# A change to a kernel

A Trainium2 kernel in raw Bass. Each change is traced through the code before it is run; then its result is given, and at the end why.

## The inputs

From the reference program:

~~~python
D_MODEL = 1024
BATCH = 1
SEQ = 256
DEPTH = 1
N_HEADS = 8
HEAD_DIM = 64
ATTN_WIDTH = N_HEADS * HEAD_DIM
ROPE_THETA = 10000.0
MOBA_BLOCK = 256
MOBA_TOPK = 3
Q_CHUNK = 64
SSM_GROUP_SIZE = 16
SSM_GROUPS = 32
SSM_WIDTH = SSM_GROUPS * SSM_GROUP_SIZE
SSM_STATE = 64
DT_MIN = 0.001
DT_MAX = 0.1
IN_WIDTH = SSM_WIDTH + 3 * ATTN_WIDTH + 2 * D_MODEL
N_EXPERTS = 32
TOP_K = 4
D_FF = D_MODEL
SWIGLU_ALPHA = 1.702
SWIGLU_LIMIT = 7.0
MOE_BLOCK = 128
NORM_EPS = 1e-6
NEG_INF = -1e30
DEPTH_2 = 2
NEG_INF_2 = -1e30
TINY = 1e-30
D_FF_2 = 2816
Q_BLOCK = 128
MLA_HEADS = 8
MLA_NOPE = 64
MLA_ROPE = 32
MLA_V = 64
MLA_Q_LORA = 256
MLA_KV_LORA = 128
GLA_HEADS = 4
GLA_DK = 64
GLA_DV = 128
GLA_GATE_RANK = 16
GLA_GATE_TAU = 16.0
GLA_CHUNK = 64
NSA_HEADS = 16
NSA_KV_GROUPS = 4
NSA_HEAD_DIM = 64
NSA_CMP_LEN = 32
NSA_CMP_STRIDE = 16
NSA_CMP_HIDDEN = 128
NSA_SEL_LEN = 64
NSA_TOP_N = 16
NSA_WINDOW = 512
NSA_Q_BLOCK = 64
NSA_FORCE_SCORE = 1e4
HY_IN = sum(HY_SPLITS)
def setup_inputs(seed=0):
    out = dict(first_inputs(seed))
    for name, value in second_inputs(seed + 1).items():
        if name != "x":
            out[name + "_2"] = value
    return out
def setup_inputs(seed=0):
    import zlib
    import numpy as np
    out = dict(_drawn_inputs(seed))
    spreads = {}
    factors = {'ffn_post_g': 3.179,
     'ssm_lam_re': 200.0,
     'b_gate': 8.0,
     'b_up': 8.0,
     'b_down': 8.0,
     'ffn_norm_2': 3.745,
     'mix_norm_2': 3.271,
     'mla_q_norm_2': 8.0,
     'mla_kv_norm_2': 8.0,
     'gla_b_a_2': 3.35,
     'gla_out_norm_2': 7.688,
     'nsa_pos_k_2': 21.42,
     'final_norm_2': 22.846,
     'nsa_pos_v_2': 23.142,
     'ssm_c_re': 4.657}
    for name, (base, spread) in spreads.items():
        noise = np.random.default_rng([zlib.crc32(name.encode()), seed]).standard_normal(out[name].shape)
        drawn = base * np.exp(spread * noise) if base else spread * noise
        out[name] = jnp.asarray(drawn.astype(out[name].dtype))
    for name, factor in factors.items():
        out[name] = (out[name] * factor).astype(out[name].dtype)
    return out
~~~

## The kernel

This version passes the check below. Parts that the changes do not touch are left out, as marked.

~~~python
from contextlib import ExitStack
import numpy as np
import concourse.bass as bass
from concourse import mybir
F32 = mybir.dt.float32
F32R = mybir.dt.float32r
BF16 = mybir.dt.bfloat16
I32 = mybir.dt.int32
ALU = mybir.AluOpType
ACT = mybir.ActivationFunctionType
AX_X = mybir.AxisListType.X
P = 128
S = 256
TT = S // P
D = 1024
KT = D // P
# ... lines 17 to 21 left out
DFF = 1024
# ... lines 23 to 26 left out
STEP_WIDTH = 2 * STEP_GATE + STEP_TILES * D
MOE_SLOTS = 64
MOE_STEPS = 2
MOE_COLS = 512
MOE_PIECE = 4096
# ... lines 32 to 49 left out
HEADS, HD = 8, 64
# ... lines 51 to 90 left out
SIGNALS = """small_loaded step_dve step_act step_pool
 cond_loaded x_loaded cond_sig cond_ready ada_ready ada_rows ada_landed1 ada_landed2 qkv_landed qkv_half gcol_ready gcol_done wide_ready wide_read
# ... lines 93 to 100 left out
 moe_bias moe_head
# ... lines 102 to 116 left out
    def wait(self, at=None):
# ... lines 118 to 125 left out
class Batch:
    def __init__(self, q, k, v, out, low=None, first=True, last=True, gate=None, cmp=None):
        self.q, self.k, self.v, self.out, self.low, self.first, self.last, self.gate, self.cmp = q, k, v, out, low, first, last, gate, cmp
# ... lines 129 to 181 left out
    before = list(order)
# ... lines 183 to 262 left out
    r, bank = k["ada_r"][:, g, :], k["ps"][(4, 0, 1)[g]]
    bias, gain = (k["ring"][it.slot][:, at + i * 512:at + (i + 1) * 512] for i in range(2))
    dve.wait_ge(s["ada_ready"], 3 + KT * g)
    vs.mark(dve.tensor_tensor(r, bank, bias, ALU.add))
    vs.wait()
    plus, times = (((64, 128), None), (None, (0, 64)), ((0, 64), (64, 128)))[g]
    if plus:
        lo, hi = plus
        vs.mark(dve.scalar_tensor_tensor(out=r[lo:hi, :], in0=r[lo:hi, :], scalar=1.0, in1=gain[lo:hi, :], op0=ALU.add, op1=ALU.mult))
    if times:
        lo, hi = times
        vs.mark(dve.tensor_tensor(r[lo:hi, :], r[lo:hi, :], gain[lo:hi, :], ALU.mult))
    vs.wait()
    dve.drain().then_inc(s["ada_rows"], 1)
def ada_columns_tensor(k, pe):
    s = k["sig"]
    pe.wait_ge(s["ada_rows"], 1)
    for c in range(4):
        mm = pe.matmul(k["ps"][6][:, 4 * c:4 * c + 4], k["ada_r"][:, 0, c * P:(c + 1) * P], con(k, "ident")[:, 0:P:32], start=True, stop=True)
    mm.then_inc(s["gcol_ready"], 1)
def ada_columns_vector(k, dve):
    s = k["sig"]
    dve.wait_ge(s["gcol_ready"], 1)
    dve.tensor_copy(k["gcol"][:, :], k["ps"][6][:, 0:16]).then_inc(s["gcol_done"], 1)
def modulation(k, kt):
    at = 4 * (kt % 4) + kt // 4
# ... lines 289 to 295 stand in the diff
    pe.wait_ge(s["ada_rows"], g + 2)
    if i == 1:
        pe.wait_ge(s["wide_read"], 1)
    sel = con(k, "ident")[:, 32 * c:32 * c + 1].to_broadcast([P, P])
    pe.matmul(k["ps"][wide_bank(i)][:, :], sel, k["ada_r"][:, g + 1, :], start=True, stop=True).then_inc(s["wide_ready"], 1)
def ada_wide_scalar(k, act, i):
    s = k["sig"]
    g, c = WIDE_ROWS[i]
    at = (2 + 2 * g) * D + c * 512
    act.wait_ge(s["wide_ready"], i + 1)
    act.activation(k["rows"][:, at:at + 512], k["ps"][wide_bank(i)][:, :], ACT.Copy).then_inc(s["wide_read"], 1)
def angles_vector(k, dve):
    s = k["sig"]
    vs = k["vs"]
    vs.mark(dve.tensor_copy(k["posf"][:, :], k["posi"][:, :]))
    vs.wait()
    ang, turns, tmp = k["rope"][:, 0, :], k["rope"][:, 1, :], k["rope"][:, 2, :]
    for name, col, freq, w in ANGLES:
        lo, hi = ANGLE_AT[name]
        vs.mark(dve.tensor_scalar(ang[:, lo:hi], con(k, freq), k["posf"][:, col:col + 1], None, ALU.mult))
    vs.wait()
    reduce_angle(dve, vs, ang, turns)
    fold_quarter(dve, vs, ang, tmp, turns)
    dve.drain().then_inc(s["angles_ready"], 1)
def reduce_angle(dve, vs, ang, turns):
# ... lines 321 to 341 left out
def norm_stats_scalar(k, act, i):
    s = k["sig"]
    for t in range(TT):
        act.wait_ge(s["x_ready"], 2 * i + t + 1)
        act.activation(k["xn"][:, t, :], k["x"][:, t, :], ACT.Square, accum_out=k["ss"][:, t:t + 1]).then_inc(s["sumsq"], 1)
# ... lines 347 to 350 left out
def stream_squares_scalar(k, act, i):
    s = k["sig"]
    for t in range(TT):
        act.wait_ge(s["x_ready"], stream_at(i) + 3 + t)
        act.activation(k["xn"][:, t, :], k["x"][:, t, :], ACT.Square, accum_out=k["ss"][:, t:t + 1]).then_inc(s["sumsq"], 1)
    act.wait_ge(s["meansq"], i + 1)
    act.activation(k["ss"][:, 2:4], k["ss"][:, 2:4], ACT.Sqrt).then_inc(s["root"], 1)
def token_scale_vector(k, dve, i, squared=False):
    s, vs = k["sig"], k["vs"]
    dve.wait_ge(s["sumsq"], 2 * i + 2)
    dve.tensor_scalar(k["ss"][:, 2:4], k["ss"][:, 0:2], 1.0 / D, EPS, ALU.mult, ALU.add).then_inc(s["meansq"], 1)
# ... lines 362 to 418 left out
def norm_rows_vector(k, dve, i):
# ... lines 420 to 422 left out
    dve.tensor_scalar(k["ss"][:, 2:4], k["ss"][:, 0:2], 1.0 / D, EPS, ALU.mult, ALU.add).then_inc(s["meansq"], 1)
# ... lines 424 to 426 left out
    for t in range(TT):
        dve.tensor_scalar(k["xn"][:, t, :], k["x"][:, t, :], k["ss"][:, 4 + t:5 + t], None, ALU.mult).then_inc(s["xn_ready"], 1)
# ... lines 429 to 446 left out
def norm_turn_tensor(k, pe, i):
    s = k["sig"]
    pe.wait_ge(s["xn_ready"], 2 * i + 2)
    for b in range(4):
        for kk in range(2):
            for t in range(TT):
                kt = 2 * b + kk
                mm = pe.transpose(k["ps"][b][:, (kk * 2 + t) * P:(kk * 2 + t + 1) * P], k["xn"][:, t, kt * P:(kt + 1) * P], con(k, "ident"))
# ... lines 455 to 686 left out
def angles_of(k, q):
    if q == 1:
        scratch = k["rows"][:, 0:2 * D]
# ... lines 690 to 768 left out
def ssm_tensor(k, pe):
# ... lines 770 to 814 left out
    for j in range(SSM_TILES):
# ... lines 816 to 821 left out
        if 11 <= j < 13:
            ada_wide_tensor(k, pe, j - 11)
# ... lines 824 to 855 left out
def rows_turn_tensor(k, pe, jobs):
    s = k["sig"]
    pe.wait_ge(s["rows_dve"], 2)
    pe.wait_ge(s["wide_read"], 2)
# ... lines 860 to 909 left out
def out_bank(k, u, single):
    return k["ps"][6] if single else k["ps"][6 + u.pair % 2]
def attend_tensor(k, pe, batches, out_free=None, between=None, after=None, fill=None, single=False):
    s = k["sig"]
    fill = fill or {}
    mask, ident = k["mask_b"][:, 0, :], k["mask_b"][:, 1, :]
    def masks(u, banks):
        ends = [[banks[side][:, lo + keys - P:lo + keys] for side in range(2)] for lo, keys in ((0, P), (P, S))]
        if u.q(0, 0).shape[0] == HD:
            for end in ends:
                for half in range(2):
                    for side in range(2):
                        rows = slice(HD * side, HD * (side + 1))
                        mm = pe.matmul(end[side][:, HD * half:HD * (half + 1)], k["mask_h"][rows, half, :], ident[rows, rows], start=False, stop=True, skip_group_check=True)
# ... lines 924 to 942 left out
    def weigh(u):
        pe.wait_ge(s["pT_copied"], u.n + 1)
        if single and u.pair - u.first_pair >= 1:
            pe.wait_ge(s["o_copied"], u.pair)
        elif u.first and u.pair - u.first_pair >= 2:
# ... lines 948 to 950 left out
        elif u.first and out_free is not None:
            pe.wait_ge(*out_free)
        o = out_bank(k, u, single)
        end = u.last and u.cmp is None
        for side in range(2):
            pe.matmul(o[HD * side:HD * (side + 1), 0:S], u.v(side, 0), k["probT"][:, u.n % 2, side, 0:S], start=u.first, stop=False)
# ... lines 957 to 966 left out
    for n, u in enumerate(batches):
        if n + 2 < len(batches):
            if ("score", n + 2) in fill:
                fill["score", n + 2]()
            score(batches[n + 2])
        if ("turn", n) in fill:
            fill["turn", n]()
# ... lines 974 to 976 left out
        if after is not None and n in after:
            after[n]()
    if "weigh" in fill:
        fill["weigh"]()
    weigh(batches[-1])
def attend_vector(k, dve, batches, ending=None, fill=None, between=None):
# ... lines 983 to 1011 left out
    for n, u in enumerate(batches):
        normalise(u)
        if fill is not None and n in fill:
            fill[n]()
# ... lines 1016 to 1025 left out
def attend_scalar(k, act, batches, ending=None, single=False):
# ... lines 1027 to 1040 left out
    def out(u):
        act.wait_ge(s["o_ready"], u.pair + 1)
        act.activation(u.out, out_bank(k, u, single)[:, 0:S], ACT.Copy).then_inc(s["o_copied"], 1)
# ... lines 1044 to 1071 left out
def nsa_batches(k):
    out = []
    for h in range(0, NSA_H, 2):
        g, at = h // (NSA_H // NSA_G), 3 * h
        for br, (kT, v) in enumerate(((k["ksT"], k["nkv"]), (k["kwT"], k["nwv"]))):
            quad = 32 * (h // 2 % 4)
            out.append(Batch(
# ... lines 1079 to 1081 left out
                out=k["cat_hi"][:, h // 2, :], low=k["cat_lo"][:, h // 2, :], first=br == 0, last=br == 1,
# ... lines 1083 to 1118 left out
def rows_split_high(k, act, name, rows):
    act.activation(k[name + "_hi"][:, :, :], rows, ACT.Copy).then_inc(k["sig"]["in_w_hi"], 1)
def rows_split_low(k, dve, name, rows):
    s = k["sig"]
    dve.wait_ge(s["in_w_hi"], MERGE_AT[name])
    low_part(dve, k[name + "_lo"][:, :, :], rows, k[name + "_hi"][:, :, :]).then_inc(s["in_w_lo"], 1)
# ... lines 1125 to 1135 left out
def merge_part_tensor(k, pe, p):
    s = k["sig"]
    i, r = divmod(p, 3)
    rows = "m" if r < 2 else ("ys", "ya")[i % 2]
    if r == 0 and i >= 2:
        pe.wait_ge(s["merged"], 2 * i - 2)
    if p == 9:
        pe.wait_ge(s["heads_T_act"], 4)
        pe.wait_ge(s["heads_T_dve"], 4)
    if p == 2:
        pe.wait_ge(s["o_copied"], 4)
    merge_split_ready(k, pe, "hT" if r < 2 else rows)
    merge_split_ready(k, pe, p)
    hi, lo = merge_high(k, p), merge_low(k, p)
    for kk in range(4):
        kt = 4 * (r % 2) + kk if r < 2 else kk
        w = [part[:, kk * 512:(kk + 1) * 512] for part in (hi, lo)]
        for t in range(TT):
            if p < 2 and t == 0:
                if p == 1:
                    pe.matmul(k["ps"][merge_bank(0, 0, 0)][:, :], k["m_hi"][:, kt, 0:P], w[1], start=False, stop=kk == 3)
                continue
            h = [k[f"{rows}_{part}"][:, kt, t * P:(t + 1) * P] for part in ("hi", "lo")]
            mm = split_product(pe, k["ps"][merge_bank(i, r // 2, t)][:, :], h, w, kt == 0, kk == 3 and r > 0)
    mm.then_inc(s["merge_ready"], 1)
def first_gate_tensor(k, pe, p, rows, low):
    s = k["sig"]
    pe.wait_ge(s["in_w_hi"], MERGE_AT[p])
    if rows == "m_lo":
        pe.wait_ge(s["in_w_lo"], MERGE_AT["hT"])
# ... lines 1166 to 1172 stand in the diff
def first_gate_fill(k, pe):
    def lows():
        for p in range(2):
            first_gate_tensor(k, pe, p, "m_lo", False)
    return {
        ("turn", 0): lambda: first_gate_tensor(k, pe, 0, "m_hi", False),
        ("score", 3): lambda: first_gate_tensor(k, pe, 1, "m_hi", False),
        ("turn", 3): lows,
        "weigh": lambda: first_gate_tensor(k, pe, 0, "m_hi", True)}
def merge_turn_tensor(k, pe, c):
    s = k["sig"]
    pe.wait_ge(s["merged"], 4 * c + 4)
    for b in range(2):
        for kk in range(2):
            for t in range(TT):
                lo = (4 * c + 2 * b + kk) * P
                mm = pe.transpose(k["ps"][b][:, (2 * kk + t) * P:(2 * kk + t + 1) * P], k["xn"][:, t, lo:lo + P], con(k, "ident"))
        mm.then_inc(s["heads_T"], 1)
def merge_turned_scalar(k, act, c):
    s = k["sig"]
    for b in range(2):
        act.wait_ge(s["heads_T"], 4 + 2 * c + b + 1)
        for kk in range(2):
            ins = act.activation(cat_part(k, 0, 4 * c + 2 * b + kk), k["ps"][b][:, kk * S:(kk + 1) * S], ACT.Copy)
        ins.then_inc(s["heads_T_act"], 1)
# ... lines 1198 to 1212 left out
def merge_gated_vector(k, dve, i):
# ... lines 1214 to 1216 left out
    for t in range(TT):
        dve.wait_ge(s["merge_sig"], 2 * i + t + 1)
        m, branch = k["msig"][:, t, :], k["ps"][merge_bank(i, 1, t)][:, :]
        row = k["xn"][:, t, c * 512:(c + 1) * 512]
# ... lines 1221 to 1375 left out
def post_norm_vector(k, dve, src, done, base, row):
    s, vs = k["sig"], k["vs"]
    def gained(u):
        half, t = divmod(u, 2)
        dve.wait_ge(done, u + 1)
        g = k["rows"][:, row * D + half * 512:row * D + (half + 1) * 512]
        vs.mark(dve.tensor_tensor(k["xn"][:, t, half * 512:(half + 1) * 512], src(half, t), g, ALU.mult))
    for u in range(3):
        gained(u)
    dve.wait_ge(done, 4)
    vs.mark(dve.tensor_tensor(k["ss"][:, 0:2], k["ss4"][:, :, 0], k["ss4"][:, :, 1], ALU.add))
    vs.wait()
    dve.tensor_scalar(k["ss"][:, 2:4], k["ss"][:, 0:2], 1.0 / D, EPS, ALU.mult, ALU.add).then_inc(s["post_mean"], 1)
    gained(3)
    dve.wait_ge(s["post_root"], base + 1)
    vs.mark(dve.reciprocal(k["ss"][:, 4:6], k["ss"][:, 2:4]))
    vs.wait()
    for t in range(TT):
        dve.scalar_tensor_tensor(out=k["x"][:, t, :], in0=k["xn"][:, t, :], scalar=k["ss"][:, 4 + t:5 + t], in1=k["x"][:, t, :], op0=ALU.mult, op1=ALU.add).then_inc(s["x_ready"], 1)
def moe_norm_scalar(k, act):
    s = k["sig"]
    for u in range(4):
        t, half = divmod(u, 2)
        act.wait_ge(s["moe_done"], u + 1)
        act.activation(k["junk"][:, :], k["total"][:, t, half * 512:(half + 1) * 512], ACT.Square, accum_out=k["ss4"][:, t, half:half + 1]).then_inc(s["post_square"], 1)
        act.wait_ge(s["post_square"], 4 + u + 1)
    act.wait_ge(s["post_mean"], 2)
    act.activation(k["ss"][:, 2:4], k["ss"][:, 2:4], ACT.Sqrt).then_inc(s["post_root"], 1)
def moe_norm_vector(k, dve):
    s, vs = k["sig"], k["vs"]
    def cols(half):
        return slice(half * 512, (half + 1) * 512)
    def gained(t, half):
        dve.wait_ge(s["moe_done"], 2 * t + half + 1)
# ... lines 1410 to 1415 stand in the diff
    vs.mark(dve.tensor_tensor(k["ss"][:, 0:2], k["ss4"][:, :, 0], k["ss4"][:, :, 1], ALU.add))
    vs.wait()
    dve.tensor_scalar(k["ss"][:, 2:4], k["ss"][:, 0:2], 1.0 / D, EPS, ALU.mult, ALU.add).then_inc(s["post_mean"], 1)
    gained(0, 1)
    dve.wait_ge(s["post_root"], 2)
    vs.mark(dve.reciprocal(k["ss"][:, 4:6], k["ss"][:, 2:4]))
    vs.wait()
    added(0, 0)
    added(1, 0)
    gained(1, 1)
    vs.wait()
    added(0, 1)
    added(1, 1)
class Unit:
    def __init__(self, n, p, at, width):
        self.n, self.p, self.at, self.width, self.light = n, p, at, width, width == 32
        self.first = self.last = None
class Event:
    def __init__(self, v, unit, i):
        self.v, self.unit, self.i = v, unit, i
        self.gate_parts = ((0, 2), (1, 3)) if unit.light else ((2 * i,), (2 * i + 1,))
        self.down_parts = (4, 5) if unit.light else (4 + i,)
        self.turn_at = self.down_at = v + 1
        self.begins, self.ends = i == 0, unit.light or i == 1
MOE_SECOND = 2
# ... lines 1441 to 1461 left out
def moe_plan():
    units, events, plan = [], [], []
    for a in range(MOE_SWEEPS):
        new, done = len(units), len(events)
        for p, kind in enumerate(MOE_KINDS):
# ... lines 1467 to 1471 left out
            for u, i in order:
                e = Event(len(events), u, i)
                u.first, u.last = e.v if e.begins else u.first, e.v
# ... lines 1475 to 1486 left out
def moe_stream():
# ... lines 1488 to 1497 left out
    first = [piece for piece in out if piece[:2] == (0, 0)]
    return first + [piece for piece in out if piece not in first], last
# ... lines 1500 to 1548 left out
def router_stats_scalar(k, act):
    s = k["sig"]
    for t in range(TT):
        act.wait_ge(s["x_ready"], 2 + t + 1)
        act.activation(k["xn"][:, t, :], k["x"][:, t, :], ACT.Square, accum_out=k["ss"][:, t:t + 1]).then_inc(s["sumsq"], 1)
# ... lines 1554 to 1560 left out
def router_stats_vector(k, dve):
# ... lines 1562 to 1572 left out
    dve.tensor_scalar(k["ss"][:, 2:4], k["ss"][:, 0:2], 1.0 / D, EPS, ALU.mult, ALU.add).then_inc(s["meansq"], 1)
# ... lines 1574 to 1579 left out
    u = MOE_PLAN[0].units[0]
    for t in range(TT):
        ins = dve.tensor_scalar(k["ones"][:, t, 0:MOE_SLOTS], con(k, "time", u.at, u.at + MOE_SLOTS), k["place"][:, t, FIRST_EXPERT:FIRST_EXPERT + 1],
                                k["ss"][:, 4 + t:5 + t], ALU.is_equal, ALU.mult)
    ins.then_inc(k["sig"]["moe_ones"], 1)
def router_tensor(k, pe):
    s = k["sig"]
    for t in range(TT):
        pe.wait_ge(s["x_ready"], 2 + t + 1)
        if t == 1:
            pe.wait_ge(s["gcol_done"], 4)
        for b in range(2):
            for kk in range(4):
                kt = 4 * b + kk
                mm = pe.transpose(k["ps"][2 * t + b][:, kk * P:(kk + 1) * P], k["x"][:, t, kt * P:(kt + 1) * P], con(k, "ident"))
            mm.then_inc(s["xT_ready"], 1)
    pe.wait_ge(s["gcol_done"], 3)
    for t in range(TT):
        pe.wait_ge(s["hT_act"], 2 + t + 1)
        pe.wait_ge(s["hT_dve"], 2 + t + 1)
        for kt in range(KT):
            c = kt % 4
            mm = pe.matmul(k["ps"][4 + t][32 * c:32 * c + 32, 0:P], k["wr"][:, kt * E:(kt + 1) * E], k["hT"][:, kt, t * P:(t + 1) * P], start=kt < 4, stop=kt >= 4)
        mm.then_inc(s["router_pe"], 1)
    for t in range(TT):
# ... lines 1605 to 1610 stand in the diff
        pe.matmul(bank[:, 2 * E:3 * E], k["one_row"][:, :], k["chosen"][:, t, :], start=t == 0, stop=t == TT - 1)
    for t in range(TT):
        for j in range(3):
            mm = pe.matmul(k["ps"][7][j * E:(j + 1) * E, 0:1], k["chosen"][:, t, :], k["one_row"][:, 0:1], start=t == 0, stop=t == TT - 1)
    mm.then_inc(s["router_pe"], 1)
    bank = k["ps"][5]
    pe.matmul(bank[:, 0:E], con(k, "before"), k["chosen"][:, 0, :], start=True, stop=True)
    pe.matmul(bank[:, E:2 * E], con(k, "before"), k["chosen"][:, 1, :], start=True, stop=False)
    pe.matmul(bank[:, E:2 * E], k["one_row"][:, :], k["chosen"][:, 0, :], start=False, stop=True).then_inc(s["router_pe"], 1)
    pe.wait_ge(s["router_dve"], ROUTER_DVE["keys_ready"])
    pe.matmul(k["ps"][7][0:1, E:2 * E], con(k, "expert")[0:E, :], k["perm"][0:E, :], start=True, stop=True)
# ... lines 1622 to 1627 stand in the diff
            mm = pe.transpose(k["ps"][3][0:E, (2 * kind + t) * P:(2 * kind + t + 1) * P], rows[:, t, :], con(k, "ident"))
    mm.then_inc(s["router_pe"], 1)
def sort_sums_tensor(k, pe):
    s = k["sig"]
    pe.wait_ge(s["router_dve"], ROUTER_DVE["weights_T_done"])
    for kind in range(2):
        for t in range(TT):
            mm = pe.matmul(k["ps"][2][:, (2 * kind + t) * E:(2 * kind + t + 1) * E], k["wT"][0:E, kind, t * P:(t + 1) * P], k["perm"][0:E, :], start=True, stop=True)
    mm.then_inc(s["router_pe"], 1)
def bias_tensor(k, pe):
    s = k["sig"]
    pe.wait_ge(s["bias_loaded"], 64)
    for t in range(TT):
        for half in range(2):
            mm = pe.matmul(k["ps"][6 - 2 * t + half][:, :], k["wT"][0:E, 1, t * P:(t + 1) * P], k["b_down"][0:E, half * 512:(half + 1) * 512], start=True, stop=True)
        mm.then_inc(s["y_init"], 1)
def router_vector(k, dve):
    s, vs = k["sig"], k["vs"]
    dve.wait_ge(s["router_pe"], ROUTER_PE["router_ready"])
    lg = k["logits"]
    dve.wait_ge(s["gcol_done"], 4)
    vs.wait()
    for t in range(TT):
        vs.mark(dve.scalar_tensor_tensor(out=lg[:, t, :], in0=k["ps"][6][:, t * E:(t + 1) * E], scalar=k["ss"][:, 4 + t:5 + t], in1=k["router_c"][:, :], op0=ALU.mult, op1=ALU.add))
    vs.wait()
# ... lines 1653 to 1683 left out
        vs.mark(dve.scalar_tensor_tensor(out=k["place"][:, t, :], in0=k["ps"][5][:, t * E:(t + 1) * E], scalar=1.0, in1=k["chosen"][:, t, :], op0=ALU.add, op1=ALU.mult))
# ... lines 1685 to 1687 left out
    vs.mark(dve.tensor_scalar(k["place"][:, :, :], k["place"][:, :, :], 1.0, None, ALU.subtract))
# ... lines 1689 to 1711 left out
def bias_split_vector(k, dve):
# ... lines 1713 to 1715 left out
    b, r, parts = k["b_gu"], k["b_rest"], k["b_parts"]
# ... lines 1717 to 1725 left out
    dve.tensor_copy(parts[hi, :], r[hi, :]).then_inc(s["moe_bias"], 1)
# ... lines 1727 to 1812 left out
def moe_tensor(k, pe, sweep, part="whole"):
    s = k["sig"]
    plan = MOE_PLAN[sweep]
    def gate_up(e, between):
# ... lines 1817 to 1836 left out
        if v == 0:
            pe.wait_ge(s["moe_bias"], 1)
# ... lines 1839 to 1848 left out
    def down(e):
# ... lines 1850 to 1857 left out
        for f in range(4):
# ... lines 1859 to 1864 left out
            for c, piece in enumerate(w):
                lo = j * P + (32 * (2 * c + h) if u.light else MOE_SLOTS * h)
                hid = k["moe_hT"][v % 4][:, lo:lo + u.width]
                for half in range(2):
                    at = f * D + half * 512
# ... lines 1870 to 2018 left out
def moe_scalar(k, act, sweep, part="whole", ends=False):
# ... lines 2020 to 2022 left out
    def gathered(g):
        q = max(g - 1, 0)
        lo, hi = gather_columns(g)
        if q >= 2:
            act.wait_ge(s["moe_gu"], units[2 * (q - 1)].first)
# ... lines 2028 to 2077 left out
def moe_ahead(k, sp, n):
    a, p, j = MOE_STREAM[n]
    sp.dma_start(k["pieces"][n][:, :], k["src"]["moe"][MOE_PIECES * FIRST_EXPERT + j, :, :]).then_inc(k["moe_landed"][n], 16)
# ... lines 2081 to 2120 left out
def ffn_tensor(k, pe, q, nxt=None):
# ... lines 2122 to 2167 left out
    def down(m):
# ... lines 2169 to 2174 left out
        def product(ff, t, half):
            acts = [ffn_acts(k, part, m)[:, ff, t * P:(t + 1) * P] for part in ("act_hi", "act_lo")]
            at = ff * D + half * 512
# ... lines 2178 to 2324 left out
def final_vector(k, dve):
    s, vs = k["sig"], k["vs"]
    dve.wait_ge(s["late_loaded"], 48)
    def gained(u):
# ... lines 2329 to 2331 left out
        vs.mark(dve.tensor_tensor(k["xn"][:, t, cols], k["x"][:, t, cols], k["final_row"][:, cols], ALU.mult))
    def mean(t):
# ... lines 2334 to 2336 left out
        dve.tensor_scalar(k["ss"][:, 2 + t:3 + t], k["ss"][:, t:t + 1], 1.0 / D, EPS, ALU.mult, ALU.add).then_inc(s["meansq"], 1)
    def finish(t):
# ... lines 2339 to 2341 left out
        dve.tensor_scalar(k["xn"][:, t, :], k["xn"][:, t, :], k["ss"][:, 4 + t:5 + t], None, ALU.mult).then_inc(s["xn_ready"], 1)
# ... lines 2343 to 2460 left out
def mla_turn_jobs(k):
    jobs, reads = [], []
    for b in range(4):
        for rows, dst in ((k["mq"], k["mqT"][0:MLA_QK, 2 * b:2 * b + 2, :].rearrange("p a b -> p (a b)")), (k["mk"], k["mkT"][b][0:MLA_QK, :])):
            jobs.append([(rows[:, t, h * MLA_QK:(h + 1) * MLA_QK], MLA_QK, ((h - 2 * b) * 2 + t) * P) for h in (2 * b, 2 * b + 1) for t in range(TT)])
            reads.append((dst, MLA_QK, 2 * S, *([MLA_QK ** -0.5] if rows is k["mq"] else [])))
# ... lines 2467 to 2672 left out
def nsa_query_rows(k, eng, steps, t, done, tmp):
    cos, sin = angle(k, k["cos"], f"b{t}"), angle(k, k["sin"], f"b{t}")
    rope_rotate(eng, steps, k["xn"][:, t, :].rearrange("p (h x) -> p h x", h=NSA_H), k["nq"][:, t, :].rearrange("p (h x) -> p h x", h=NSA_H),
                NSA_H, HD // 2, cos, sin, tmp)
    eng.drain().then_inc(done, 1)
def nsa_key_rows(k, eng, steps, t, w, done, tmp):
    cos, sin = angle(k, k["cos"], f"b{t}"), angle(k, k["sin"], f"b{t}")
    kd = k["kd"][:, t, w, :, :, :]
    rows = (k["nkv"], k["nwv"])[w]
    rope_rotate(eng, steps, kd[:, :, 0, :], rows[:, t, 0:NSA_G * HD].rearrange("p (h x) -> p h x", h=NSA_G), NSA_G, HD // 2, cos, sin, tmp)
# ... lines 2683 to 2689 left out
def nsa_turn_jobs(k):
# ... lines 2691 to 2696 left out
    four(lambda c, t: k["xn"][:, t, c * P:(c + 1) * P], k["nqT"], 8, HD ** -0.5)
# ... lines 2698 to 2850 left out
def program(nc, src, out):
    ctx = ExitStack()
    with ctx:
# ... lines 2854 to 2863 left out
        def place(stack, name, shape, dt=F32):
            t = stack.enter_context(nc.sbuf_tensor(name, shape, dt))
            k[name] = t
            return t
        a = ExitStack()
        front = [place(a, f"piece{i}", [P, MOE_PIECE]) for i in (3, 5, 6, 7, 4)]
        place(a, "b_parts", [P, 4 * DFF // 2], BF16)
# ... lines 2871 to 2881 left out
        behind = place(ctx, "behind_ring", [P, 5 * MOE_PIECE + DFF - 3 * SLOT])
        place(ctx, "x", [P, TT, D])
# ... lines 2884 to 2892 left out
        place(ctx, "xn", [P, TT, D])
# ... lines 2894 to 2937 left out
        place(one, "rows", [P, 6 * D])
        k["qk"] = k["rows"][:, 0:2 * D].rearrange("p (t d) -> p t d", t=TT)
# ... lines 2940 to 2957 left out
        place(a, "table", [P, 4, 2, SSM_Q, S])
        place(a, "ssm_r", [P, 2, 2, 2, S])
        a.close()
        tables = [k["table"][:, q, :, :, :].rearrange("p a b c -> p (a b c)") for q in range(4)]
        k["tmp_dve_mix"], k["tmp_pool"] = (tables[q].rearrange("p (a b) -> p a b", a=4) for q in range(2))
        k["ssm_sig"] = tables[2][:, 0:1024].rearrange("p (a b) -> p a b", a=2)
        a = ExitStack()
        merge_rooms.append(place(a, "merge_room2", [P, 2048], F32R)[:, :])
        place(a, "ya_lo", [P, 4, S], F32R)
        merge_rooms.append(place(a, "merge_room3", [P, 2048], F32R)[:, :])
        place(a, "ys_hi", [P, 4, S], F32R)
        a.close()
        k["merge_rooms"] = merge_rooms
        a = ExitStack()
        place(a, "qkT", [P, 8, S])
        place(a, "yaT", [P, 4, S])
        place(a, "prob", [P, 2, 2, 3 * P])
        place(a, "probT", [P, 2, 2, 3 * P])
        place(a, "msig", [P, 2, 512])
        place(a, "cat0", [P, 2, 4, S], F32R)
        place(a, "ya_hi", [P, 4, S], F32R)
        k["qT"], k["kT"] = k["qkT"][:, 0:4, :], k["qkT"][:, 4:8, :]
        a.close()
        mix.close()
        first = dict(k)
# ... lines 2983 to 2990 stand in the diff
        k["b_down"] = k["xeT"][:, 1, :, :].rearrange("p a b -> p (a b)")
        for name in ("logits", "wexp", "chosen", "place", "over", "level"):
            place(moe, name, [P, TT, E])
        place(moe, "wr", [P, KT * E])
        k["moe_hT"] = [work[:, 1280:1536], work[:, 1536:1792], k["moe_hT_2"][:, :], k["wr"][:, :]]
        place(moe, "cum", [P, TT * E])
        place(moe, "router_c", [P, E])
        place(moe, "top8", [P, TT, 8])
        for name in ("keys", "perm", "most"):
            place(moe, name, [P, E])
        place(moe, "perm_b", [P, E], BF16)
        place(moe, "counts", [P, 4])
        place(moe, "order", [P, E], I32)
        place(moe, "crowded", [P, 1], I32)
        k["moe_gate"], k["moe_sg"], k["moe_up"] = work[:, 0:256], work[:, 256:512], work[:, 512:768]
        k["junk_row"] = work[:, 0:1024]
        k["moe_h"] = work[:, 768:1280].rearrange("p (a b) -> p a b", a=2)
        k["y_sb"], k["shareT"] = work[:, 1792:2304], work[:, 2304:2560]
        k["lgT"] = work[:, 512:768]
        k["wT"] = k["y_sb"].rearrange("p (a b) -> p a b", a=2)
        k["pieces"] = over_mix + [front[0], front[4]] + front[1:4] + [over_rows]
        k["total"] = k["hT"][:, :, :].rearrange("p a b -> p (a b)").rearrange("p (t d) -> p t d", t=TT)
        moe.close()
        one.close()
        k["ring"] = first["ring"] = ring
        first.update({n: k[n] for n in ("b_down", "b_gu", "b_rest", "b_parts", "logits", "wexp", "wT", "chosen", "place", "over", "level", "cum", "top8", "keys", "wr", "router_c", "lgT",
# ... lines 3017 to 3057 left out
        second["rsig"], second["rsig2"] = k["xn"][:, :, 0:512], k["xn"][:, :, 512:1024]
# ... lines 3059 to 3077 left out
        f = first
# ... lines 3079 to 3085 left out
        moba, mla, nsa = moba_batches(f), mla_batches(second), nsa_batches(third)
        qk_jobs = [[(k["xn"][:, t, (2 * b + c) * P:(2 * b + c + 1) * P], P, (2 * c + t) * P) for c in range(2) for t in range(TT)] for b in range(4)]
        qk_reads = [(f["qkT"][:, 2 * b:2 * b + 2, :].rearrange("p a b -> p (a b)"), P, 2 * S, *([HD ** -0.5] if b < 2 else [])) for b in range(4)]
        qkv_dst = [f["qk"][:, :, 0:512], f["qk"][:, :, 512:1024], f["v"]]
        mix_bank = lambda half, t: k["ps"][4 + 2 * half + t][:, :]
        @block.sync
        def _(sp):
            def stream(items):
                for it in items:
                    if it.free is not None:
                        sp.wait_ge(*it.free)
                    name, i = it.src
                    if isinstance(it, Part):
                        sp.dma_start(k["ring"][it.slot][:, it.at:it.at + it.width], src[name][i, :, it.lo:it.lo + it.width]).then_inc(it.sem, 16)
                        continue
                    sp.dma_start(k["ring"][it.slot][:, 0:it.width], src[name][i, :, 0:it.width]).then_inc(k["landed"][it.slot], 16)
            s = k["sig"]
            sp.dma_start(f["cond"][:, 2 * KT:3 * KT], src["c"]).then_inc(s["cond_loaded"], 16)
            sp.dma_start(k["posi"][:, :], src["pos"]).then_inc(s["small_loaded"], 16)
            sp.dma_start(k["consts"][:, :], src["consts"]).then_inc(s["small_loaded"], 16)
            sp.dma_start(k["params"][:, :], src["params"]).then_inc(s["small_loaded"], 16)
            sp.dma_start(k["x"][:, :, :], src["x"].rearrange("o (t p) d -> p (o t) d", p=P)).then_inc(s["x_loaded"], 16)
            stream(before)
            sp.wait_ge(s["merge_ready"], 12)
            for j in range(3):
# ... lines 3111 to 3120 stand in the diff
            sp.dma_start(f["b_down"][0:E, :], src["b_down"]).then_inc(s["bias_loaded"], 16)
            sweeps_sync(f, sp)
            stream(after)
            sp.wait_ge(s["out_ready"], 12)
            sp.dma_start(k["final_row"][:, :], src["final_norm"]).then_inc(s["late_loaded"], 16)
            for t in range(TT):
                sp.wait_ge(k["sig"]["xn_ready"], 2 * 8 + t + 1)
                sp.dma_start(out.rearrange("o (t p) d -> p (o t) d", p=P)[:, t, :], k["xn"][:, t, :]).then_inc(k["sig"]["stored"], 16)
            sp.wait_ge(k["sig"]["stored"], 16 * TT)
        @block.scalar
        def _(act):
            s = k["sig"]
            for each in (k, f, second, third):
                each["acs"] = Steps(act, s["step_act"]) if each is k else k["acs"]
            cond_scalar(f, act)
            act.wait_ge(s["small_loaded"], 48)
            ssm_prep_scalar(f, act, 0)
            act.wait_ge(s["x_loaded"], 16)
            act.drain().then_inc(s["x_ready"], 2)
            norm_stats_scalar(k, act, 0)
            ssm_prep_scalar(f, act, 1)
            ssm_turns_scalar(f, act, 0)
            angles_scalar(f, act)
            ssm_turns_scalar(f, act, 1)
            ssm_trig_scalar(f, act, 0)
            ssm_trig_scalar(f, act, 1)
            ssm_turns_scalar(f, act, 2)
            ssm_turns_scalar(f, act, 3)
            first_norm_scalar(f, act)
            ssm_trig_scalar(f, act, 2)
            act.wait_ge(s["proj_ready"], 1)
            act.activation(f["uT"][:, 0:2, :].rearrange("p a b -> p (a b)"), k["ps"][0][:, :], ACT.Copy).then_inc(s["proj_act"], 1)
            ssm_trig_scalar(f, act, 3)
            act.wait_ge(s["proj_ready"], 2)
            act.activation(f["uT"][:, 2:4, :].rearrange("p a b -> p (a b)"), k["ps"][1][:, :], ACT.Copy).then_inc(s["proj_dve"], 1)
            rows_read_scalar(f, act, qkv_dst, 0)
            gelu_scalar(f, act, 0)
            rows_read_scalar(f, act, qkv_dst, 1)
            gelu_scalar(f, act, 1)
            for i in range(2):
                ada_wide_scalar(f, act, i)
            rows_read_scalar(f, act, qkv_dst, 2)
            gelu_scalar(f, act, 2)
            gelu_scalar(f, act, 3)
            act.activation(f["m_hi"][:, :, :], k["hT"][:, :, :], ACT.Copy).then_inc(s["in_w_hi"], 1)
            glu_scalar(f, act)
# ... lines 3167 to 3180 stand in the diff
            ffn_weights_high(k, act, 0, 0, 0)
            ffn_scalar(k, act, 0, gain["ffn", 0], lambda: in_weights_high(second, act, HY_IN, 0, 0))
            for half in range(2):
                ffn_norm_scalar(second, act, 3, gain["mix", 0], half)
            in_weights_high(second, act, HY_IN, 0, 1)
            in_weights_high(second, act, HY_IN, 1, 0)
            stream_squares_scalar(k, act, 3)
            in_weights_high(second, act, HY_IN, 1, 1)
            hy_read(second, act, 0, 0)
            for t in range(TT):
                lora_squares_scalar(second, act, t)
            lora_root_scalar(second, act)
            hy_read(second, act, 0, 1)
            turned_copy(second, act, True, lora_rows(second, 0)[1], 4, HY_T + 2)
            turned_copy(second, act, True, lora_rows(second, 2)[1], 6, HY_T + 4)
            in_weights_high(second, act, HY_IN, 2, 0)
            gla_soft_scalar(second, act)
            in_weights_high(second, act, HY_IN, 2, 1)
            lora_read(second, act, 0, 0)
            gla_exp_scalar(second, act)
            hy_read(second, act, 0, 2)
            in_weights_high(second, act, HY_IN, 3, 0)
            lora_read(second, act, 0, 1)
            in_weights_high(second, act, HY_IN, 3, 1)
            turned_copy(second, act, True, gla_heads(second, 1)[1], 5, HY_T + 6)
# ... lines 3206 to 3247 left out
        def _(dve):
# ... lines 3249 to 3259 left out
            ssm_mix_vector(f, dve)
            ada_vector(f, dve, 0)
            ada_columns_vector(f, dve)
            first_norm_vector(f, dve)
            ssm_mix_ends_vector(f, dve)
            dve.drain().then_inc(s["ssm_prep_dve"], 1)
            ssm_angles(f, dve, 2)
            k["vs"].mark(dve.tensor_copy(k["mask_b"][:, 0, :], con(k, "causal")))
            k["vs"].mark(dve.tensor_copy(k["mask_b"][:, 1, :], con(k, "ident")))
            k["vs"].mark(dve.tensor_copy(k["mask_h"][:, :, :].rearrange("p a b -> p (a b)"), con(k, "causal_keys")))
            ssm_angles(f, dve, 3)
            ssm_first_vector(f, dve)
            ssm_vector(f, dve, range(0, 11))
            ada_vector(f, dve, 1)
            ssm_vector(f, dve, range(11, 16))
            ada_vector(f, dve, 2)
            ssm_skip(f, dve, 3)
            for t in range(TT):
                dve.wait_ge(*((s["proj_act"], 3) if t == 0 else (s["proj_dve"], 3)))
                rope_rotate(dve, k["vs"], k["xn"][:, t, :].rearrange("p (h x) -> p h x", h=16), f["qk"][:, t, :].rearrange("p (h x) -> p h x", h=16), 16, 32,
                            angle(k, k["cos"], f"a{t}"), angle(k, k["sin"], f"a{t}"), f["tmp_dve_mix"])
                dve.drain().then_inc(s["rows_dve"], 1)
            ssm_gate_vector(f, dve, 0)
            turn_read(f, dve, qk_reads, 0, 1)
            ssm_gate_vector(f, dve, 1)
            attend_vector(f, dve, moba, fill={1: lambda: stream_split_low(f, dve), 2: lambda: merge_split_low(f, dve, 0)})
            merge_vector(f, dve)
            bias_split_vector(f, dve)
            post_norm_vector(f, dve, mix_bank, s["post_square"], 0, 2)
            router_stats_vector(f, dve)
            router_vector(f, dve)
            sort_vector(f, dve)
            sweeps_vector(f, dve)
            moe_norm_vector(f, dve)
            ffn_weights_low(k, dve, 0, 0, 0)
            ffn_vector(k, dve, 0, gain["ffn", 0])
            in_weights_low(second, dve, HY_IN, 0, 0)
            for u in range(3):
                ffn_add_vector(k, dve, 0, u)
            ffn_norm_vector(second, dve, 3, gain["mix", 0], 0)
            ffn_add_vector(k, dve, 0, 3)
            ffn_norm_vector(second, dve, 3, gain["mix", 0], 1)
            in_weights_low(second, dve, HY_IN, 0, 1)
            in_weights_low(second, dve, HY_IN, 1, 0)
            token_scale_vector(k, dve, 3)
            in_weights_low(second, dve, HY_IN, 1, 1)
            hy_read(second, dve, 1, 0)
            lora_norm_vector(second, dve)
            turned_copy(second, dve, False, rank_rows(second)[1], 7, HY_T + 1)
            turned_copy(second, dve, False, lora_rows(second, 1)[1], 5, HY_T + 3)
            gla_gate_vector(second, dve)
            in_weights_low(second, dve, HY_IN, 2, 0)
            hy_read(second, dve, 1, 1)
            in_weights_low(second, dve, HY_IN, 2, 1)
            for t in range(TT):
                lora_read(second, dve, 1, t)
# ... lines 3316 to 3332 left out
            attend_vector(second, dve, mla, lambda: gla_turned_vector(second, dve), fill={0: lambda: gla_out_vector(second, dve)},
# ... lines 3334 to 3373 left out
            nsa_key_rows(third, dve, k["vs"], 1, 1, s["rows_dve"], k["tmp_dve"])
            nsa_turn_read(third, dve, 9, 1)
            attend_vector(third, dve, nsa)
            out_weights_low(third, dve, NSA_OUT, 1)
            for u in range(2):
                out_add_vector(third, dve, 8, u)
            ffn_weights_low(k, dve, 3, 0, 0)
            out_add_vector(third, dve, 8, 2)
            ffn_weights_low(k, dve, 3, 0, 1)
            ffn_norm_vector(k, dve, 7, gain["ffn", 3], 0)
            out_add_vector(third, dve, 8, 3)
            ffn_vector(k, dve, 3, gain["ffn", 3])
            final_vector(k, dve)
        @block.tensor
        def _(pe):
            s = k["sig"]
            for name, ahead in (("down_done", 2),):
                pe.drain().then_inc(s[name], ahead)
            norm_turn_tensor(k, pe, 0)
            pe.wait_ge(s["cond_ready"], 1)
            for j in range(3):
                ada_tensor(f, pe, j)
            ada_columns_tensor(f, pe)
            pe.wait_ge(s["hT_act"], 2)
            pe.wait_ge(s["hT_dve"], 2)
# ... lines 3399 to 3408 stand in the diff
            gather_tensor(f, pe, 0)
            sort_tensor(f, pe)
            sweeps(f, pe, moe_tensor)
            stream_turn_tensor(k, pe, 2, 0)
            ffn_tensor(k, pe, 0, nxt=3)
            in_first_tensor(second, pe, HY_IN)
            for t in range(TT):
                hy_project_tensor(second, pe, 0, t, (1,))
            hy_project_tensor(second, pe, 1, 0, (0,))
            pe.wait_ge(s["proj_act"], HY_BASE // 2 + 1)
            pe.wait_ge(s["proj_dve"], HY_BASE // 2 + 1)
            turn_one(second, pe, rank_rows(second)[0], 7)
            hy_project_tensor(second, pe, 1, 0, (1,))
            pe.wait_ge(s["lora_n"], 4)
            for c in range(3):
                turn_one(second, pe, lora_rows(second, c)[0], 4 + c)
            gla_gate_tensor(second, pe)
            hy_project_tensor(second, pe, 1, 1)
            lora_tensor(second, pe, 0)
            hy_project_tensor(second, pe, 2, 0)
            lora_tensor(second, pe, 1)
            hy_project_tensor(second, pe, 2, 1)
            pe.wait_ge(s["proj_act"], HY_BASE // 2 + 2)
            pe.wait_ge(s["proj_dve"], HY_BASE // 2 + 2)
            pe.wait_ge(s["lora_act"], 4)
# ... lines 3434 to 3461 left out
            attend_tensor(second, pe, mla, (s["gla_out"], 2), last_heads, fill={("score", 2): last_turned},
                          after={2: lambda: gla_turn_tensor(second, pe), 3: first_products})
# ... lines 3464 to 3510 left out
            attend_tensor(third, pe, nsa, (s["cmp_kT_read"], 2), window_keys, after={
# ... lines 3512 to 3532 left out
def on_rows(a, rows=P):
# ... lines 3534 to 3536 left out
def expert_pieces(gate, up, down_):
# ... lines 3538 to 3540 left out
    rows = down_.reshape(n, MOE_STEPS, 4, P, D).transpose(0, 1, 3, 2, 4).reshape(n, MOE_STEPS, P, MOE_PIECE)
    return np.concatenate([gate_up, rows], axis=1).reshape(n * MOE_PIECES, P, MOE_PIECE)
def ffn_pieces(gate, up, down_):
# ... lines 3544 to 3546 left out
    return np.concatenate([gate_up, down_.reshape(n, STEP_TILES, P, D).transpose(0, 2, 1, 3).reshape(n, P, -1)], axis=2)
# ... lines 3548 to 3579 left out
def layout(a):
# ... lines 3581 to 3613 left out
    arr["final_norm"] = np.broadcast_to(a["final_norm_2"], (P, D))
    rows = lambda v: np.repeat(v.reshape(4, 512), 32, axis=0)
    none = np.ones(D, np.float32)
    gains = np.stack([none, w["mix_pre_g"], w["mix_post_g"], none, w["ffn_pre_g"], w["ffn_post_g"]]).reshape(3, ADA_GROUP)
    arr["ada"] = np.zeros((9, P, SLOT), np.float32)
    for g in range(3):
# ... lines 3620 to 3623 left out
        arr["ada"][3 * g + 2, :, 2 * ADA_GROUP:ADA_TAIL] = np.concatenate([rows(a["ada_b"][0][cols]), rows(gains[g])], axis=1)
# ... lines 3625 to 3632 left out
    arr["b_gu"] = np.stack([w["b_gate"].reshape(E, 4, 256), w["b_up"].reshape(E, 4, 256)], axis=2).reshape(E, -1)
# ... lines 3634 to 3647 left out
    kcv = np.stack([part[1].reshape(D, NSA_G, HD), part[2].reshape(D, NSA_G, HD)], axis=2).reshape(D, 512)
# ... lines 3649 to 3654 left out
def kernel(**inputs):
# ... lines 3656 to 3660 left out
    out = nc.dram_tensor("out", (1, S, D), F32, kind="ExternalOutput").ap()
# ... lines 3662 to 3664 left out
~~~

## The check

Each version is built for the chip and then run in the instruction-level simulator with its race detector on. The run must end, and the outputs must be finite and agree with the reference within bounds. A version can fail by a data race, a semaphore race, a deadlock, NaN or inf, wrong values, a read of memory that it has not written, or a refusal by the build. The simulator fills memory that was never written with NaN and refuses most reads of bytes that still belong to an earlier tile.

## Change 1, to the kernel above

~~~diff
--- before.py
+++ after.py
@@ -289,7 +289,7 @@
     return k["gcol"][:, at + 2:at + 3], k["gcol"][:, at:at + 1]
 WIDE_ROWS = ((0, 0), (0, 1), (1, 2), (1, 3))
 def wide_bank(i):
-    return (0, 0, 6, 7)[i]
+    return (0, 0, 0, 1)[i]
 def ada_wide_tensor(k, pe, i):
     s = k["sig"]
     g, c = WIDE_ROWS[i]
@@ -1166,7 +1166,7 @@
     if low:
         pe.wait_ge(s["in_w_lo"], MERGE_AT[p])
     if p == 0 and rows == "m_hi" and not low:
-        pe.wait_ge(s["wide_read"], 4)
+        pe.wait_ge(s["wide_read"], 2)
     w = merge_low(k, p) if low else merge_high(k, p)
     for kk in range(4):
         pe.matmul(k["ps"][merge_bank(0, 0, 0)][:, :], k[rows][:, 4 * p + kk, 0:P], w[:, kk * 512:(kk + 1) * 512], start=p == 0 and rows == "m_hi" and not low and kk == 0, stop=False)
@@ -1410,6 +1410,7 @@
         vs.mark(dve.tensor_tensor(k["xn"][:, t, cols(half)], k["total"][:, t, cols(half)], k["rows"][:, 5 * D + half * 512:5 * D + (half + 1) * 512], ALU.mult))
     def added(t, half):
         dve.scalar_tensor_tensor(out=k["x"][:, t, cols(half)], in0=k["xn"][:, t, cols(half)], scalar=k["ss"][:, 4 + t:5 + t], in1=k["x"][:, t, cols(half)], op0=ALU.mult, op1=ALU.add).then_inc(s["x_ready"], 1)
+    dve.wait_ge(s["wide_read"], 4)
     gained(0, 0)
     gained(1, 0)
     dve.wait_ge(s["post_square"], 8)
@@ -1605,6 +1606,8 @@
         pe.wait_ge(s["router_dve"], ROUTER_DVE[f"folded_read {t}"])
         mm = pe.matmul(k["ps"][6][:, t * E:(t + 1) * E], k["lgT"][:, t * P:(t + 1) * P], con(k, "fold"), start=True, stop=True)
     mm.then_inc(s["router_pe"], 1)
+    for i in (2, 3):
+        ada_wide_tensor(k, pe, i)
     pe.wait_ge(s["router_dve"], ROUTER_DVE["chosen"])
     bank = k["ps"][6]
     for t in range(TT):
@@ -1622,6 +1625,7 @@
     pe.matmul(k["ps"][7][0:1, 2 * E:3 * E], k["counts"][0:E, 0:1], k["perm"][0:E, :], start=True, stop=True).then_inc(s["router_pe"], 1)
 def sort_tensor(k, pe):
     s = k["sig"]
+    pe.wait_ge(s["wide_read"], 4)
     pe.wait_ge(s["router_dve"], ROUTER_DVE["weights_ready"])
     for kind, rows in enumerate((k["place"], k["wtok"])):
         for t in range(TT):
@@ -2983,8 +2987,8 @@
         moe = ExitStack()
         over_mix = [place(moe, "piece0", [P, MOE_PIECE])]
         a = ExitStack()
-        place(a, "b_gu", [P, 2 * DFF])
-        place(a, "b_rest", [P, 2 * DFF])
+        k["b_gu"] = first["rows"][:, 3 * D:5 * D]
+        k["b_rest"] = k["xn"][:, :, :].rearrange("p a b -> p (a b)")
         a.close()
         over_mix += [place(moe, f"piece{i}", [P, MOE_PIECE]) for i in (1, 2)]
         place(moe, "xeT", [P, 2, KT, 2 * MOE_SLOTS])
@@ -3111,10 +3115,9 @@
                 sp.dma_start(f["b_gu"][j * E:(j + 1) * E, :], src["b_gu"]).then_inc(s["bias_loaded"], 16)
             moe_ahead(f, sp, 3)
             moe_ahead(f, sp, 0)
+            moe_ahead(f, sp, 1)
             sp.wait_ge(s["out_ready"], 2)
             moe_ahead(f, sp, 5)
-            sp.wait_ge(s["moe_bias"], 1)
-            moe_ahead(f, sp, 1)
             sp.wait_ge(s["out_ready"], 4)
             moe_ahead(f, sp, 2)
             moe_ahead(f, sp, 4)
@@ -3167,14 +3170,14 @@
             turn_read(f, act, qk_reads, 0, 0)
             act.wait_ge(s["rows_dve"], 2)
             merge_split_high(f, act, 1)
-            for i in (2, 3):
-                ada_wide_scalar(f, act, i)
             attend_scalar(f, act, moba, single=True)
             merge_scalar(f, act)
             sqrt_table_scalar(f, act)
             router_weights_scalar(f, act)
             post_norm_scalar(f, act, s["out_ready"], (1, 2, 3, 4), mix_bank, s["post_square"], 0)
             router_stats_scalar(f, act)
+            for i in (2, 3):
+                ada_wide_scalar(f, act, i)
             router_scalar(f, act)
             sweeps_scalar(f, act)
             moe_norm_scalar(f, act)
@@ -3399,10 +3402,8 @@
             u_tensor(f, pe, 0)
             ssm_tensor(f, pe)
             rows_turn_tensor(f, pe, qk_jobs)
-            for i in (2, 3):
-                ada_wide_tensor(f, pe, i)
             turned(k, pe, 4)
-            attend_tensor(f, pe, moba, (s["wide_read"], 4), fill=first_gate_fill(f, pe), single=True)
+            attend_tensor(f, pe, moba, (s["wide_read"], 2), fill=first_gate_fill(f, pe), single=True)
             merge_tensor(f, pe)
             router_const_tensor(f, pe)
             router_tensor(f, pe)
~~~

### Trace

1. The diff, in order.
- `wide_bank`: wide products 2 and 3 move from PSUM banks 6 and 7 to banks 0 and 1.
- `first_gate_tensor`: the `wide_read` wait drops from 4 to 2.
- `moe_norm_vector`: gains a wait `wide_read` 4.
- `router_tensor`: issues wide products 2 and 3 after the fold products.
- `sort_tensor`: gains a wait `wide_read` 4.
- `b_gu` becomes `rows[:, 3D:5D]`, and `b_rest` becomes flat `xn`.
- Sync: piece 1 loads before the `out_ready` 2 wait, and the `moe_bias` wait goes.
- Scalar: the two wide copies move from before attention to between `router_stats_scalar` and `router_scalar`.
- Tensor: the old wide products go, and attention's `out_free` becomes (`wide_read`, 2).

2. Counts for the wide chain. Each `ada_wide_tensor` adds 1 to `wide_ready`, and each `ada_wide_scalar` waits `i + 1` and adds 1 to `wide_read`. Copies 0 and 1 stay early and give 2. `rows_turn_tensor` waits for 2, so the new waits for 2 in the first gate and in `out_free` are already met. Copies 2 and 3 give 3 and 4. Totals stay at 4, and no wait for 4 is left before the router.

3. Did the old wait for 4 also protect banks 6 or 7 from older readers? The removed products wrote banks 6 and 7 at the same PE position, with only `pe.wait_ge(s["ada_rows"], g + 2)` in front. Those banks therefore had to be free there already. The copies of the removed products were the only accesses that the wait for 4 had to cover. Splits used by the first gate have their own waits, `in_w_hi` at `MERGE_AT[p]` and `in_w_lo`. `turned(k, pe, 4)` still stands before attention.

4. Banks 0 and 1 in the router. The transposes write `ps[2 * t + b]`: t=0 fills banks 0 and 1, t=1 fills banks 2 and 3. Before the router products PE waits `hT_act` and `hT_dve` at 3, then 4, which are the evacuations of these banks. The wide products come after both waits. Do they meet other router work? Fold and counts use banks 6 and 7, `before` uses 5, the logits 4 and 5, the sort 3 and 2. Banks 0 and 1 have no other printed writer there. Different PSUM banks do not collide, as the Trainium skill's "PSUM — Partial Sum Buffer" states. Each wide product is a single start=True matmul over 512 fp32, one full bank.

5. The next users of banks 0 and 1. `gather_tensor(f, pe, 0)` follows `router_tensor` in the PE program, but comes before `sort_tensor`, which holds the new wait. Could gather write bank 0 before ACT's copy of it? The printed ACT order has both wide copies before `router_scalar`, and the last products of `router_tensor` wait for `keys_ready`, a DVE value. DVE's dependence on `router_scalar` (the exponentials) is in left-out lines. The banks and waits of gather part 0 are left out too. The wait's place before the sort suggests that gather part 0 uses other banks, but this is not shown.

6. Can ACT and PE lock? ACT waits `wide_ready` 3 before `router_scalar`. PE reaches wide product 2 after `x_ready` 3 and 4, `gcol_done` 3 and 4, `hT_act` 4, `hT_dve` 4 and `folded_read 0` and `folded_read 1`. The folded reads are `router_dve` increments, so DVE's by name. `hT_act` is the ACT evacuation, for which `router_stats_scalar` has room in lines 1554-1560. DVE's stats wait for `sumsq`, which ACT supplies before. The next PE wait, `chosen`, comes after the wide products, and so does anything needed from `router_scalar`. No cycle appears in the printed lines.

7. Destination of the late copies. For i=2, `at = (2 + 2) * 1024 + 2 * 512 = 5120`; for i=3 it is 5632. That is rows 5D:6D. The only printed reader is `gained` in `moe_norm_vector`, now behind `dve.wait_ge(s["wide_read"], 4)`. `post_norm_vector` uses row 2, at 2048:3072, filled by copies 0 and 1. Both rows stay clear of 3D:5D = 3072:5120.

8. Is `ada_r` still intact at its late read? It was written by `ada_vector` for g=2, and `ada_rows` 3 orders that. Its place lies in left-out lines. If it shared room with the mix stage, pieces 0 to 2 would cover it before the router. The printed mix pieces (`table`, `ssm_r`, `merge_room2`, `ya_lo`, `merge_room3`, `ys_hi`, `qkT`, `yaT`, `prob`, `probT`, `msig`, `cat0`, `ya_hi`) do not name it. This stays open and cannot carry a verdict.

9. New `b_gu`. Shape [128, 2048] fp32 equals `2 * DFF`, and `first["rows"]` exists since `first = dict(k)` follows its placement. The list in `first.update` carries `b_gu` and `b_rest` into `f`. The DMA runs after `merge_ready` 12. Known users of `rows` are 0:2D for qk and angle scratch, then row 2 and row 5, all disjoint from 3D:5D. A later danger is `over_rows`, 4096 columns wide: kept off row 5, within 0:5120 it must begin at or before 1024, so it also covers row 2. Its load must then follow DVE's row 2 reads in `post_norm_vector`, which come after `bias_split_vector` on the same queue. VectorE is strict FIFO by the Trainium skill's "TensorE: Matmul & The Clock Gate", and completion of the later read carries the earlier one.

10. New `b_rest` in `xn`. `merge_turn_tensor` has PE read `xn` into banks 0 and 1, raising `heads_T` to 8. Could DVE overwrite `xn` during those reads? `heads_T_dve` shows that DVE evacuates the turned halves, and the scalar twin waits `4 + 2 * c + b + 1`, 8 at the end. A DVE wait of that size inside `merge_vector` puts all transposes before `bias_split_vector`. The vector twin is in left-out lines, but out products need its result. After the split, `post_norm_vector` writes `xn` on the same engine, first waiting on `done`. The split's last read, `tensor_copy(parts[hi, :], r[hi, :])`, is a read before a later write in one FIFO queue. ACT squares in `post_norm_scalar` go to `junk`, not `xn`.

11. Piece 1. Formerly `b_gu` held its first 2048 columns, loaded after `merge_ready` 12, so that half is free at the new time. The second half was `b_rest`, written by DVE after `merge_vector`. Now it is filled by DMA, possibly while `msig` or `cat` are live. Does it overlap them? The base of the mix stack is in left-out lines, so no overlap can be computed. With both old tenants gone, the removed `moe_bias` wait protects nothing in piece 1. PE still waits `moe_bias` 1 in `moe_tensor`, and `b_parts` is untouched.

12. Legality and space. The views add no storage, and the removed pair was closed before piece 1 was placed. Dtypes are fp32 on both sides. `a.close()` on an empty stack does nothing. ACT reads PSUM and writes SBUF as before.

13. Weighing. The printed lines show no fault. The riskiest new accesses are the early DMA into piece 1's second half and the late read of `ada_r`, both resting on unseen placement. Among printed accesses the riskiest is the reuse of bank 0, closed by `pe.wait_ge(s["hT_act"], 2 + t + 1)` and its DVE twin before it, and by `wide_read` 4 before the sort. The forecast is a pass, with a data race as the main alternative.

Verdict before the run: it passes the check (chance of passing: 66 in 100).

### Result

The version failed with a data race.

~~~text
RaceCondition: Single-core race (core 0)
WRITE(xn) without proper synchronization with prior op READ(xn) which is DVE instruction #343, but this WRITE is only synchronized with DVE instructions through #342.
Prior Instruction I-13020 : DVE TensorCopy wait:S[step_dve]>=233 out=[dt.bfloat16@b_parts_set+131072:[[2048, 32], [1, 2048]]] in=[dt.float32@xn_set+131072:[[2048, 32], [1, 2048]]]  update:S[moe_bias]++1
Current Instruction I-13022 : DVE TensorTensor wait:S[post_square]>=1 out=[dt.float32@xn_set:[[2048, 128], [1, 512]]] in=[dt.float32@bank_set+2048:[[4096, 128], [1, 512]], dt.float32@rows_set+2048:[[6144, 128], [1, 512]]] op=AluOpType.mult  update:S[step_dve]++1
~~~

## Trying a fix

The message pairs two DVE instructions. Prior I-13020, DVE #343, is `dve.tensor_copy(parts[hi, :], r[hi, :]).then_inc(s["moe_bias"], 1)`: offset 131072 / 2048 is partition 64, so it reads `xn` on partitions 64 to 95. Current I-13022 is the first `gained` of `post_norm_vector`, writing `xn` columns 0 to 511 on 128 partitions; it waits `post_square` 1 and is synchronized only through #342. The change set this off by making `b_rest` a view of `xn`. Step 10 relied on queue order, which does not count as completion. The copy adds to `moe_bias`, not `step_dve`, and nothing marked stands between it and that write, so a `vs.wait()` there cannot cover it. DVE needs `moe_bias` at 1 before that write; waiting between the two calls leaves the helper alone. Later printed `xn` writes follow it.

~~~diff
--- before.py
+++ after.py
@@ -3289,4 +3289,5 @@
             merge_vector(f, dve)
             bias_split_vector(f, dve)
+            dve.wait_ge(s["moe_bias"], 1)
             post_norm_vector(f, dve, mix_bank, s["post_square"], 0, 2)
             router_stats_vector(f, dve)
~~~

The wait counts the one printed increment of `moe_bias`, made by the copy itself just before on DVE, so the read of `xn` has ended before `gained(0)` writes, and the wait cannot lock. `moe_tensor` still sees 1. The run may have stopped before the later parts of the change: the early load of piece 1, the late read of `ada_r`, and banks 0 and 1 against the first gather. Those rest on left-out lines and hold the chance down. Chance of passing: 66 in 100.

The patched version failed with a semaphore race.

~~~text
SemaphoreRace: SP (I-142) increments semaphore 171:bias_loaded from 48 to 64 and is not ordered after DVE (I-13011)'s wait for it >= 48, which can be met by SP (I-131) (incremented it to 16), SP (I-132) (incremented it to 32), SP (I-133) (incremented it to 48) and also by SP (I-132) (incremented it to 32), SP (I-133) (incremented it to 48) and this update: on hardware the wait may pass after either.
~~~

### A second try, on top of the first

The `xn` message is gone, so the first patch stands; another fault of the change now shows. I-131 to I-133 are the three `b_gu` loads, taking `bias_loaded` to 48. I-142 is the `b_down` load, taking it to 64. DVE I-13011 waits for 48, likely in `bias_split_vector`. The loads complete independently, so I-142 with I-132 and I-133 also makes 48, while I-131's rows may be missing. Step 11 held that the removed `sp.wait_ge(s["moe_bias"], 1)` protected nothing. It ordered I-142 after DVE's wait, because DVE raises `moe_bias` after passing it; the `out_ready` waits do not. That removed line has to return, behind the early piece 1. After `moe_ahead(f, sp, 5)` it also keeps the old order for pieces 2 and 4.

~~~diff
--- before.py
+++ after.py
@@ -3119,4 +3119,5 @@
             sp.wait_ge(s["out_ready"], 2)
             moe_ahead(f, sp, 5)
+            sp.wait_ge(s["moe_bias"], 1)
             sp.wait_ge(s["out_ready"], 4)
             moe_ahead(f, sp, 2)
~~~

The `b_down` load is now issued only after DVE has raised `moe_bias`, hence after its wait for 48, so the fourth increment cannot be counted there. The split needs only the three earlier loads, so SP and DVE do not lock; this wait stood in the same place before the change. Piece 1 still loads early. What remains is its room, the late read of `ada_r` and the first gather's banks, which left-out lines decide. Chance of passing: 77 in 100.

The patched version passed the check.

The run, in the simulator and not on a chip, confirms the two waits together. The first wait was run without the second and met the semaphore race; the second was not run without the first. Together they remove both faults, but the second also holds pieces 2 and 4 behind the split, which neither message asks for; piece 1 stays early. In the second try, "has to return" is too strong: the race concerns only the `b_down` load, so the wait directly before that load should do. Its "protected nothing" leaves out step 11's "in piece 1".

## Why change 1 failed

First rule, from the message: to the race detector, queue position alone does not order a DVE write after an earlier DVE read. In the passing kernel `b_rest` lay outside `xn`, in room that piece 1 took over after the `moe_bias` wait. Second rule, settled from the tools' source: for a `>=` wait, an uncounted increment is safe when ordered after the wait or after the counted increments. The old `moe_bias` wait gave the former.

Chip harm of the `xn` pair is unlikely. By the model of held instructions in the Trainium skill's "VectorE: DVE Perf Modes", an instruction whose SBUF output starts in another quadrant than the last SBUF output starts only when every earlier Vector instruction has finished. The copy writes `b_parts` from partition 64 and the later write starts at partition 0, so some instruction after the copy, at the latest that write, is held (not run). If so, the first wait only shows the check an order that the chip keeps anyway; the semaphore race is a hazard on hardware, as its message says.

The trace in hindsight. Step 10 reached the exact pair and closed it wrongly: "The split's last read ... is a read before a later write in one FIFO queue." The printed code showed the gap: the copy's only increment is `moe_bias`, while elsewhere this code orders many dependent DVE steps with `vs.mark` and `vs.wait()`, and `gained` waits only on `done`.

Step 9's "completion of the later read carries the earlier one" is a different claim and is not shown false: it rests on a wait for a later instruction's completion. Step 10 had no such wait between the copy and the write.

Step 11 says the removed `moe_bias` wait "protects nothing in piece 1", but never asks what else it held back. It also stood before the `b_down` load, which adds 16 to the same `bias_loaded` as the three `b_gu` loads. The second run showed the resulting semaphore race; the patched version restores that order.

Step 13's "The printed lines show no fault" is false: the copy, its increment and the later write of `xn` are all printed. Of the second fault the loads are printed, but DVE's wait for 48 is in left-out lines and only the message shows it. The accesses that step 13 called riskiest were not the ones that failed.

To carry over. When a buffer is moved onto one that is written later, by the same engine or another, check that a wait before that write shows the last read to be complete, by the reader's own increment or by one that can only come after it, or, on the same engine, that an explicit drain stands between the two. When a wait is removed, check every later increment that it held back: where another wait, a `>=` one as here, counts the same semaphore without counting that increment, it is safe if the increment is ordered after that wait or after the increments that the wait counted.
